# A change to a kernel

A Trainium2 kernel in Tile. Each change is traced through the code before it is run; then its result is given, and at the end why.

## The inputs

From the reference program:

~~~python
D_MODEL = 1024
BATCH = 1
SEQ = 2048
DEPTH = 1
DEC_BATCH = 8
DEC_SEQ = 4
PAST_LEN = 8192
PAGE_SIZE = 128
HEAD_DIM = 64
N_HEADS = 8
N_KV_HEADS = 2
GROUP = N_HEADS // N_KV_HEADS
ATTN_DIM = N_HEADS * HEAD_DIM
KV_DIM = N_KV_HEADS * HEAD_DIM
WINDOW = 128
BLOCK = WINDOW
ROPE_THETA = 500000.0
ROPE_DIM = HEAD_DIM // 4
CONV_DIM = D_MODEL // 2
CONV_WIDTH = 31
FFN_DIM = -(-8 * D_MODEL // (3 * 256)) * 256
RMS_EPS = 1e-6
LN_EPS = 1e-5
NEG_INF = -1e30
IN_SIZES = (ATTN_DIM, KV_DIM, KV_DIM, CONV_DIM, CONV_DIM, D_MODEL, D_MODEL)
IN_COLS = sum(IN_SIZES)
IN_SPLITS = tuple(int(s) for s in np.cumsum(IN_SIZES)[:-1])
kernel_name = "hybrid_conformer_conv_swa_sink_decoder_step"
_first_inputs = setup_inputs
_narrow_inputs = setup_inputs
~~~

The reference program's inputs, by name, type and shape:

~~~text
x_prompt: float32 [1, 2048, 1024]
x_sample: float32 [8, 4, 1024]
state_k_win: float32 [1, 8, 128, 2, 64]
state_v_win: float32 [1, 8, 128, 2, 64]
state_conv: float32 [1, 8, 30, 512]
c_prompt: float32 [1, 1024]
c_sample: float32 [8, 1024]
norm1_g: float32 [1, 1024]
norm2_g: float32 [1, 1024]
w_ada: float32 [1, 1024, 6144]
b_ada: float32 [1, 6144]
w_in: float32 [1, 1024, 3840]
sinks: float32 [1, 8]
w_attn_o: float32 [1, 512, 1024]
conv_w: float32 [1, 31, 512]
conv_b: float32 [1, 512]
conv_ln_g: float32 [1, 512]
conv_ln_b: float32 [1, 512]
w_conv_o: float32 [1, 512, 1024]
w_out: float32 [1, 1024, 1024]
w_ffn_in: float32 [1, 1024, 5632]
w_ffn_out: float32 [1, 2816, 1024]
final_norm_g: float32 [1024]
~~~

## The kernel

This version passes the check below. Parts that the changes do not touch are left out, as marked.

~~~python
from functools import partial
from contextlib import ExitStack
import numpy as np
import concourse.bass as bass
import concourse.tile as tile
from concourse import mybir
from concourse._compat import with_exitstack
F32 = mybir.dt.float32
F32R = mybir.dt.float32r
AF = mybir.ActivationFunctionType
ALU = mybir.AluOpType
AX = mybir.AxisListType
D = 1024
T = 2048
NB_S = 8
S_LEN = 4
NS = NB_S * S_LEN
# ... lines 18 to 20 left out
CD = 512
CW = 31
FF = 2816
KD = D // 128
KC = CD // 128
# ... lines 26 to 30 left out
GROUPS = [
    dict(t0=0, np=1024, w=1024, chunks=[(0, 512), (512, 512)]),
    dict(t0=1024, np=1024, w=1056, chunks=[(0, 352), (352, 352), (704, 352)]),
]
SLOT = 1056
VROWS = [("b_ada", 48), ("norm1_g", 8), ("norm2_g", 8), ("conv_b", 4), ("conv_ln_g", 4), ("conv_ln_b", 4)]
def host_constants():
# ... lines 38 to 66 left out
    return dict(cs=cs, mask=mask, smask=sm, ident=np.eye(128, dtype=f))
# ... lines 68 to 94 left out
    n = free_size(rhs)
    if rhs.dtype == F32:
        return 4 * max(n, 128) / 2.4
    return max(n, 256) / 2.4 + 2.6
class Builder:
    def __init__(self, ctx, tc, a, o):
        self.tc, self.nc, self.a, self.o = tc, tc.nc, a, o
        self.V = Timed(self.nc.vector, dve_cost)
# ... lines 103 to 109 stand in the diff
        self.small = ctx.enter_context(tc.tile_pool(name="small", bufs=2))
        self.pmm = ctx.enter_context(tc.tile_pool(name="pmm", bufs=4, space=P))
        self.pss = ctx.enter_context(tc.tile_pool(name="pss", bufs=2, space=P))
        self.ptt = ctx.enter_context(tc.tile_pool(name="ptt", bufs=2, space=P))
        self.xT_d = [[self.dram(f"xT{g}_{f}", (128, GROUPS[g]["w"])) for f in range(KD)] for g in range(2)]
        self.gate_d = [[self.dram(f"gate{g}_{m}", (128, GROUPS[g]["w"])) for m in range(16)] for g in range(2)]
        self.tasks = []
        self.soon = []
        self.task_t = 0.0
        self.task_dt = 4700
        self.bg = []
        self.plan = []
        self.raws, self.units = [], []
    def dram(self, name, shape):
        return self.nc.dram_tensor(name, shape, F32, kind="Internal").ap()
    def slot(self, name, w=SLOT, dt=F32):
        return self.big.tile([128, w], dt, tag="s", name=name)
    def tmp(self, name, w=512, dt=F32):
        return self.tmpp.tile([128, w], dt, tag="tmp", name=name)
    def mm(self):
        return self.pmm.tile([128, 512], F32, tag="mm", name="mm")
    def ps(self):
        return self.pss.tile([128, 512], F32, tag="ps", name="ps")
    def pt(self):
        return self.ptt.tile([128, 512], F32, tag="pt", name="pt")
    def add_unit(self, key, fill):
        self.plan.append((key, fill))
    def w_dma(self):
        i = len(self.raws)
        if i < self.n_boot:
            raw = self.slot("wr0", 1024)
# ... lines 141 to 143 left out
        self.raws.append(raw)
    def w_conv(self):
        i = len(self.units)
        raw = self.raws[i]
        if i in self.boot_direct:
            self.raws[i] = None
            self.units.append((raw, None))
            return
        if i in self.boot_ada:
            hi, lo = self.slot("bh", 1024, F32R), self.slot("bl", 1024, F32R)
        else:
            hi = self.wpp.tile([128, 1024], F32R, tag="wh", name="wh")
            lo = self.wpp.tile([128, 1024], F32R, tag="wl", name="wl")
        self.nc.scalar.activation(out=hi, in_=raw, func=AF.Copy)
        eng = self.V if i in self.boot_ada else self.nc.gpsimd
        eng.tensor_tensor(out=lo, in0=raw, in1=hi.bitcast(F32), op=ALU.subtract)
        self.raws[i] = None
        self.units.append((hi, lo))
    NBUF = 4
    def raw_to(self, n):
        while len(self.raws) < n:
            self.w_dma()
    def conv_to(self, n):
        while len(self.units) < n:
            self.w_conv()
    def w_prefetch(self):
# ... lines 170 to 172 left out
        while True:
            nu = len(self.units)
            if len(self.raws) < min(n, nu + 2):
# ... lines 176 to 293 left out
        self.V.t = max(self.V.t, self.T.t - lag)
# ... lines 295 to 310 left out
        self.V.t = self.T.t
# ... lines 312 to 314 left out
    def gemm(self, ps, cw, terms, hi_first=False):
# ... lines 316 to 323 left out
    def gemm_tile(self, unit, act, c0, cw, nk=8, mo=0, hi_first=False):
        wh = unit[0].rearrange("p (k m) -> p k m", k=nk)
        wl = unit[1].rearrange("p (k m) -> p k m", k=nk)
        ps = self.mm()
# ... lines 328 to 331 left out
    def gemm_group(self, keys, act, g, evac, hi_first=False, ready=None):
        units = [self.w_next(k) for k in keys]
        evs = [evac(k) for k in keys]
        chunks = GROUPS[g]["chunks"]
        for n, (c0, cw) in enumerate(chunks):
            while ready is not None and ready() < c0 + cw:
                self.step(self.bg)
            for u, ev in zip(units, evs):
# ... lines 340 to 342 left out
                if n == len(chunks) - 1:
                    self.w_done()
    def sample_cols(self, g, c0, cw):
        if g == 1 and c0 + cw == GROUPS[1]["w"]:
# ... lines 347 to 352 left out
    def params_load(self):
        nc, a = self.nc, self.a
        crow = self.crow = self.slot("crow", 1024)
        nc.sync.dma_start(out=crow[0:1], in_=a["c_prompt"])
        nc.sync.dma_start(out=crow[1:9], in_=a["c_sample"])
        self.ident = self.const.tile([128, 128], F32, name="ident")
        nc.sync.dma_start(out=self.ident, in_=a["ident"])
    def params(self):
# ... lines 361 to 370 left out
        self.uh = c.tile([128, KC, CW - 1], F32, name="uh")
        self.V.memset(self.uh, 0.0)
        ps = self.pt()
        for k in range(KD):
            self.T.transpose(ps[:, k * 9:k * 9 + 9], crow[:9, k * 128:k * 128 + 128], self.ident[:9, :9])
# ... lines 376 to 380 left out
        self.V.tensor_tensor(out=self.cs2[:, :, 9:], in0=cT[:, :, :9], in1=self.cs2[:, :, :9].bitcast(F32), op=ALU.subtract)
        self.mods = {n: c.tile([128, KD, 9], F32, name=f"mod_{n}") for n in self.MODN}
    def vec_load(self):
        nc, a, c = self.nc, self.a, self.const
        rows = self.vrows = self.slot("vrows", 128)
# ... lines 386 to 392 left out
    def vec_turn(self):
        r0 = sum(n for _, n in VROWS)
        rows, self.vrows = self.vrows, None
        ps = self.pt()
        self.T.transpose(ps[:, :r0], rows[:r0, :], self.ident[:r0, :r0])
        self.V.tensor_copy(self.vec, ps[:, :r0])
    def params2(self):
        nc, a, c = self.nc, self.a, self.const
        self.cw = c.tile([128, KC, CW], F32, name="cw")
        wr = self.slot("cwr", CD)
        nc.sync.dma_start(out=wr[:CW], in_=a["conv_w"][0])
        ps = self.pt()
        for i in range(KC):
            self.T.transpose(ps[:, i * CW:(i + 1) * CW], wr[:CW, i * 128:i * 128 + 128], self.ident[:CW, :CW])
        self.V.tensor_copy(self.cw.rearrange("p i w -> p (i w)"), ps[:, :KC * CW])
# ... lines 408 to 412 left out
        self.sink_s = c.tile([128, 2], F32, name="sink_s")
        for v in range(2):
            for j in range(4):
                nc.sync.dma_start(out=self.sink_s[j * 32:j * 32 + 32, v:v + 1],
                                  in_=a["sinks"][0, v * 4 + j:v * 4 + j + 1].partition_broadcast(32))
        self.kg = c.tile([128, 128 + SLOT], F32, name="kg")
        nc.gpsimd.memset(self.kg[:, :128], 0.0)
# ... lines 420 to 426 stand in the diff
        r = self.voff[name] + i
        return self.vec[:, r:r + 1]
    MODN = ("B1", "A1", "G1", "B2", "A2", "G2")
    def ada_unit(self, q, u):
        nc = self.nc
        w = self.w_next(("ada", q, u))
        wh, wl = (t and t.rearrange("p (k m) -> p k m", k=2) for t in w)
        if u == 0:
            self.ada_flush()
            self.ada_ps = self.mm()
        ps = self.ada_ps
        for k in range(2):
            first, last = u == 0 and k == 0, u == 3 and k == 1
            if wl is None:
                self.T.matmul(ps[:18], self.cT[:, 2 * u + k], wh[:, k], start=first, stop=last)
                continue
            c = self.cs2[:, 2 * u + k, :]
            self.T.matmul(ps[:18], c, wh[:, k], start=first, stop=False)
            self.T.matmul(ps[:18], c, wl[:, k], start=False, stop=last)
# ... lines 446 to 449 left out
        row = self.tmp("arow")
        self.V.tensor_copy(row[:18], ps[:18])
        def tail():
            pt = ps
            for i in range(4):
                self.T.transpose(pt[:, i * 18:i * 18 + 18], row[:18, i * 128:i * 128 + 128], self.ident[:18, :18])
            n, f0 = self.MODN[q // 2], (q % 2) * 4
            dst = self.mods[n][:, f0:f0 + 4]
            p3 = pt[:, :72].rearrange("p (f b) -> p f b", f=4)
            r = self.voff["b_ada"] + q * 4
            self.V.tensor_tensor(out=dst, in0=p3[:, :, 9:], in1=self.vec[:, r:r + 4].unsqueeze(2).to_broadcast([128, 4, 9]), op=ALU.add)
            self.V.tensor_tensor(out=dst, in0=p3[:, :, :9], in1=dst, op=ALU.add)
            if n[0] == "A":
                r = self.voff["norm%s_g" % n[1]] + f0
                self.V.scalar_tensor_tensor(out=dst, in0=dst, scalar=1.0, in1=self.vec[:, r:r + 4].unsqueeze(2).to_broadcast([128, 4, 9]),
                                            op0=ALU.add, op1=ALU.mult)
        self.ada_tail = tail
    def ada_flush(self):
        if self.ada_tail is not None:
            self.ada_tail()
            self.ada_tail = None
    def ada_next(self):
        while self.used < len(self.plan) and self.plan[self.used][0][0] == "ada":
            self.ada_unit(*self.plan[self.used][0][1:])
    def tok_tiles(self, g, c0, cw):
        out = []
        c = c0
        while c < c0 + cw:
            w = min(128, c0 + cw - c)
            out.append((c, w))
            c += w
        return out
    def x_cols(self, g, c0, w):
        if c0 >= 1024:
            return self.a["x_sample"].rearrange("b t d -> (b t) d")[c0 - 1024:c0 - 1024 + w]
        t0 = GROUPS[g]["t0"] + c0
        return self.a["x_prompt"][0, t0:t0 + w]
    def x_load(self, g, c0, cw):
        out = []
        for c, w in self.tok_tiles(g, c0, cw):
            xt = self.slot("xt", 1024)
            self.nc.sync.dma_start(out=xt[:w], in_=self.x_cols(g, c, w))
            out.append((c, w, xt))
        return out
    def x_block(self, g, c0, cw, tiles, ss, keep, squares=True, act=False):
        nc = self.nc
        nf = min(KD, 512 // cw)
        for n, f0 in enumerate(range(0, KD, nf)):
            ps = self.mm() if squares is None and n % 4 > 1 else self.pt()
            for f in range(f0, f0 + nf):
                for c, w, xt in tiles:
                    o = (f - f0) * cw + c - c0
                    self.T.transpose(ps[:, o:o + w], xt[:w, f * 128:f * 128 + 128], self.ident[:w, :w])
            dst = keep[f0] if keep is not None else self.tmp("xst")[:, :nf * cw]
            if n % 2 or act:
                nc.scalar.activation(out=dst, in_=ps[:, :nf * cw], func=AF.Copy)
# ... lines 506 to 516 left out
    def x_squares(self, tiles, ss, vector=False):
# ... lines 518 to 530 left out
        self.V.tensor_tensor(out=s, in0=s, in1=ss[:, 1, t0:t0 + n], op=ALU.add)
        self.V.tensor_scalar(out=s, in0=s, scalar1=1.0 / D, scalar2=RMS_EPS, op0=ALU.mult, op1=ALU.add)
        self.nc.gpsimd.tensor_tensor(out=s, in0=s, in1=self.mhalf.to_broadcast([128, n]), op=ALU.pow)
    def x_second(self):
        ss = self.ss1
        blocks = [(i * 256, 256) for i in range(4)] + [(1024, NS)]
        tiles = self.x_load(1, *blocks[0])
        yield None
        for i, (c0, cw) in enumerate(blocks):
# ... lines 540 to 557 left out
        ps = self.ps()
# ... lines 559 to 571 left out
        self.V.scalar_tensor_tensor(out=t[:, :pw], in0=x[:, :pw], scalar=self.mods[A][:, f, 0:1], in1=rb[:, :pw],
                                    op0=ALU.mult, op1=ALU.mult)
# ... lines 574 to 599 left out
    def h_chunk(self, g, keep, rb, c0, cw, fs=range(KD)):
        for f in fs:
            if self.h[f] is None:
                self.h[f] = (self.slot("hh", dt=F32R), self.slot("hl", dt=F32R))
            xv = keep[f] if keep is not None else self.x_fetch()
# ... lines 605 to 608 left out
    def x_fetch(self, n=1):
        while self.x_order and len(self.xs) < 3 + n:
            f, c0, cw = self.x_order.pop(0)
            t = self.tmp("xx")
            self.nc.scalar.dma_start(out=t[:, :cw], in_=self.xT_d[1][f][:, c0:c0 + cw])
            self.xs.append(t[:, :cw])
        return self.xs.pop(0) if n else None
    def h_second(self):
        rbs = []
        self.x_order = [(f, c0, cw) for c0, cw in GROUPS[1]["chunks"] for f in range(KD)]
        self.xs = []
        self.x_fetch(0)
        for c0, cw in GROUPS[1]["chunks"]:
            toks = [(c, min(128 - c % 128, c0 + cw - c)) for c in range(c0, c0 + cw) if c == c0 or c % 128 == 0]
            dg = self.tmp("dg")
            for c, w in toks:
                p0 = c % 128
                self.V.tensor_scalar(out=dg[:, c - c0:c - c0 + w], in0=self.ident[:, p0:p0 + w],
# ... lines 627 to 631 left out
            rbs.append(dg)
        while not self.h2_free:
            yield None
        for i, (c0, cw) in enumerate(GROUPS[1]["chunks"]):
# ... lines 636 to 638 left out
    def in_evac(self, key):
        nc = self.nc
        kind, g, i = key
        W = GROUPS[g]["w"]
        if kind == "gb":
            sg = self.sg = self.slot("sg")
            def evac(ps, c0, cw):
                nc.scalar.activation(out=sg[:, c0:c0 + cw], in_=ps[:, :cw], func=AF.Sigmoid)
        elif kind == "ga":
            sg = self.sg
            u = self.u[i] = self.slot(f"u{i}", CW - 1 + 1024)
            self.V.tensor_copy(u[:, :CW - 1], self.uh[:, i])
            def evac(ps, c0, cw):
                pw, smp = self.sample_cols(g, c0, cw)
                self.V.tensor_tensor(out=u[:, CW - 1 + c0:CW - 1 + c0 + pw], in0=ps[:, :pw], in1=sg[:, c0:c0 + pw], op=ALU.mult)
                if smp:
                    self.V.tensor_tensor(out=self.us[:, i], in0=ps[:, pw:cw], in1=sg[:, c0 + pw:c0 + cw], op=ALU.mult)
        elif kind in "kvq":
            if kind == "k":
                self.cs = [self.slot("cosT"), self.slot("sinT")]
                t0 = GROUPS[g]["t0"]
                for s in range(2):
                    nc.sync.dma_start(out=self.cs[s][:, :W], in_=self.a["cs"][s][:, t0:t0 + W])
                self.sw = [self.slot(f"sw{s}") for s in range(2)]
                for s in self.sw:
                    nc.gpsimd.memset(s, 0.0)
                if g == 1:
                    nc.scalar.activation(out=self.kg[:, :128], in_=self.kg[:, 1024:1152], func=AF.Copy)
                dst = self.kg[:, 128:128 + W]
            elif kind == "v":
                dst = self.vT = self.slot("vT")
            else:
                dst = self.slot(f"q{i}")
                self.q.append(dst)
            def evac(ps, c0, cw):
                nc.scalar.activation(out=dst[:, c0:c0 + cw], in_=ps[:, :cw], func=AF.Copy)
        else:
            def evac(ps, c0, cw):
                st = self.tmp("gst")
                nc.scalar.activation(out=st[:, :cw], in_=ps[:, :cw], func=AF.Copy)
                nc.scalar.dma_start(out=self.gate_d[g][i][:, c0:c0 + cw], in_=st[:, :cw])
        return evac
    def in_done(self, key):
        nc = self.nc
        kind, g, i = key
# ... lines 684 to 691 stand in the diff
            self.rope(self.kg[:, 128:128 + W], self.sw[0], W)
        elif kind == "q":
            then = (lambda: self.tasks.append(self.attn_gen(g))) if i == 3 else None
            self.rope(self.q[i][:, :W], self.sw[(i + 1) % 2], W, then)
            if i == 3:
                self.cs = self.sw = None
    def mixer_in(self, g, skip=0):
        order = self.in_order(g)[skip:]
        if g == 1:
            self.boot_state(g)
            self.tasks += self.finals
            self.task_dt = 4000
            self.gemm_group(order[:3], self.h, g, self.in_evac, True, lambda: self.h_ready)
            for key in order[:3]:
                self.in_done(key)
            order = order[3:]
        for key in order:
# ... lines 709 to 715 stand in the diff
            if key == ("gate", g, 14):
                self.gate_start(g)
            self.ada_next()
        self.h = None
    def boot_state(self, g):
        self.q = []
        self.u = [None] * KC
        self.u_ready = [False] * KC
    def rope(self, x, sw, W, then=None):
# ... lines 725 to 730 left out
        def rest():
# ... lines 732 to 734 left out
            self.V.tensor_tensor(out=x[:80], in0=x[:80], in1=sw[:80, :W], op=ALU.add)
            if then is not None:
                yield None
                then()
        self.soon.append(rest())
    def hist_raws(self):
        raws = [self.tmp("hraw") for _ in range(2)]
        for r in range(2):
            self.nc.sync.dma_start(out=raws[r][:120], in_=self.a["state_conv"][0, r * 4:r * 4 + 4].rearrange("b t c -> (b t) c"))
        return raws
    def hist_load(self, raws):
        hist = [self.slot(f"hist{i}", 2 * NB_S * 34).rearrange("p (i b t) -> p i b t", i=2, b=NB_S) for i in range(2)]
        def fill():
            for r in range(2):
                ps = self.pt()
                for i in range(KC):
                    self.T.transpose(ps[:, i * 120:i * 120 + 120], raws[r][:120, i * 128:i * 128 + 128], self.ident[:120, :120])
                for i in range(KC):
                    self.V.tensor_copy(hist[i // 2][:, i % 2, r * 4:r * 4 + 4, :CW - 1],
                                       ps[:, i * 120:i * 120 + 120].rearrange("p (b t) -> p b t", t=CW - 1))
                raws[r] = None
                yield None
            for i in range(KC):
                self.V.tensor_copy(hist[i // 2][:, i % 2, :, CW - 1:], self.bview(self.us[:, i]))
        return hist, fill()
    def conv_state_out(self):
        nc, o = self.nc, self.o
        ps = self.pt()
        for i in range(KC):
# ... lines 764 to 783 stand in the diff
                if w == 0:
# ... lines 785 to 799 stand in the diff
            hist = self.hist_load(raws)
            yield from hist[1]
            hist = hist[0]
            for i in range(KC):
                for b in (0, 4):
                    v = hist[i // 2][:, i % 2, b:b + 4]
                    win = bass.AP(tensor=v.tensor, offset=v.offset, ap=[v.ap[0], (34, 4), (1, S_LEN), (1, CW)])
                    pr = self.tmp("cpr", 16 * CW).rearrange("p (b t w) -> p b t w", t=S_LEN, w=CW)
                    self.V.tensor_tensor(out=pr, in0=win, in1=self.cw[:, i].unsqueeze(1).unsqueeze(1).to_broadcast([128, 4, S_LEN, CW]),
                                         op=ALU.mult)
                    ds = dw[i][:, 1024 + b * S_LEN:1040 + b * S_LEN]
                    self.V.tensor_reduce(out=self.bview(ds), in_=pr, op=ALU.add, axis=AX.X)
                    self.V.tensor_scalar(out=ds, in0=ds, scalar1=self.v("conv_b", i), scalar2=None, op0=ALU.add)
                    yield 0
            hist = None
        sm = self.slot("csum")
        self.V.tensor_tensor(out=sm[:, :W], in0=dw[0][:, :W], in1=dw[1][:, :W], op=ALU.add)
        yield 0
        for i in (2, 3):
            self.V.tensor_tensor(out=sm[:, :W], in0=sm[:, :W], in1=dw[i][:, :W], op=ALU.add)
            yield 0
        yield None
        for c0, cw in chunks:
            s = slice(c0, c0 + cw)
            ps = self.ps()
            self.T.matmul(ps[:, :cw], self.ones, sm[:, s], start=True, stop=True)
            for i in range(KC):
                self.V.scalar_tensor_tensor(out=dw[i][:, s], in0=ps[:, :cw], scalar=-1.0 / CD, in1=dw[i][:, s],
                                            op0=ALU.mult, op1=ALU.add)
                if i == 0:
                    nc.scalar.activation(out=sm[:, s], in_=dw[0][:, s], func=AF.Square)
            yield 0
            for i in range(1, KC):
                sq = self.tmp("csq")
                nc.scalar.activation(out=sq[:, :cw], in_=dw[i][:, s], func=AF.Square)
                self.V.tensor_tensor(out=sm[:, s], in0=sm[:, s], in1=sq[:, :cw], op=ALU.add)
            yield None
        for c0, cw in chunks:
            yield None
            ps = yield from self.rstd_bcast(g, sm, c0, cw, self.mean_c, LN_EPS)
            for i in range(KC):
                self.V.tensor_tensor(out=dw[i][:, c0:c0 + cw], in0=dw[i][:, c0:c0 + cw], in1=ps[:, :cw], op=ALU.mult)
        for i in range(KC):
            nc.scalar.activation(out=dw[i][:, :W], in_=dw[i][:, :W], func=AF.Silu, scale=self.v("conv_ln_g", i), bias=self.v("conv_ln_b", i))
        sm = None
        self.cv = []
        while self.h is not None:
            yield None
        for i in range(KC):
            self.cv.append(self.split(dw[i], W, "c"))
            dw[i] = None
            yield 0
    def rstd_bcast(self, g, sm, c0, cw, ones, eps):
# ... lines 853 to 855 left out
        ps = self.ps()
# ... lines 857 to 861 left out
        full = sum(1 for _, w in toks if w == 128)
        if full:
            self.V.tensor_scalar(out=vs[:, :full], in0=ps[:, :full], scalar1=eps, scalar2=None, op0=ALU.add)
        if full < n:
            w = toks[-1][1]
            self.V.tensor_scalar(out=vs[:w, full:n], in0=ps[:w, full:n], scalar1=eps, scalar2=None, op0=ALU.add)
        nc.gpsimd.tensor_tensor(out=vs[:, :n], in0=vs[:, :n], in1=self.mhalf.to_broadcast([128, n]), op=ALU.pow)
# ... lines 869 to 881 stand in the diff
        self.T.transpose(ps[:, :128], self.vT[:, n * 128:n * 128 + 128], self.ident)
        self.vz_write(self.vz[i], ps[:, :128])
        if g == 1 and n == 7:
            st = self.tmp("vst", 128)
            self.V.tensor_copy(st, ps[:, :128])
            nc.sync.dma_start(out=self.o["v_win_prompt"][0, 0].rearrange("t v d -> t (v d)"), in_=st)
    ROWS = (slice(0, 64), slice(64, 128))
    def k_stack(self, n, bi):
        nc, R = self.nc, self.ROWS
        src = self.kg[:, (n + 1) * 128:(n + 2) * 128]
        half = (bi + 1) % 2
        for kv in range(2):
            for r in range(2):
                nc.scalar.activation(out=self.kh[R[r], kv, half], in_=src[R[kv]], func=AF.Copy)
            nc.gpsimd.tensor_tensor(out=self.kl[R[kv], half], in0=src[R[kv]], in1=self.kh[R[kv], kv, half].bitcast(F32), op=ALU.subtract)
    def q_stack(self, n, kv):
        nc, r, o = self.nc, self.ROWS[kv], self.ROWS[1 - kv]
        qs = self.tmp("qst", dt=F32R).rearrange("p (j t) -> p j t", j=4)
        for j in range(4):
            src = self.q[j][r, n * 128:n * 128 + 128]
            nc.scalar.activation(out=qs[r, j], in_=src, func=AF.Copy)
            nc.gpsimd.tensor_tensor(out=qs[o, j], in0=src, in1=qs[r, j].bitcast(F32), op=ALU.subtract)
        return qs
    def attn_scores(self, qs, kv, mask):
        nc = self.nc
        r = self.ROWS[kv]
# ... lines 908 to 911 left out
        for jp in range(2):
            ps = self.ps()
            p = self.tmp("p")
            P += [p[:, :256], p[:, 256:]]
            for e in range(2):
                j = jp * 2 + e
                out = ps[:, e * 256:e * 256 + 256]
                self.T.matmul(out, qs[:, j], self.kh[:, kv].rearrange("p h t -> p (h t)"), start=True, stop=False)
                self.T.matmul(out, qs[r, j], self.kl[r].rearrange("p h t -> p (h t)"), start=False, stop=True)
            for e in range(2):
                j = jp * 2 + e
                self.V.tensor_tensor_reduce(out=P[j], in0=ps[:, e * 256:e * 256 + 256], in1=mask,
                                               scale=1.0, scalar=-3e38, op0=ALU.add, op1=ALU.max, accum_out=mx[:, j:j + 1])
        sink = self.sink[:, kv * 4:kv * 4 + 4]
        self.V.scalar_tensor_tensor(out=mx, in0=mx, scalar=0.125, in1=sink, op0=ALU.mult, op1=ALU.max)
        self.V.tensor_tensor(out=es, in0=sink, in1=mx, op=ALU.subtract)
        self.V.tensor_scalar(out=mx, in0=mx, scalar1=-1.0, scalar2=None, op0=ALU.mult)
# ... lines 929 to 932 left out
    def attn_normalise(self, st):
        nc = self.nc
        P, den, es = st
        self.V.tensor_tensor(out=den, in0=den, in1=es, op=ALU.add)
        self.V.reciprocal(out=den, in_=den)
        for j in range(4):
            nc.gpsimd.tensor_scalar(out=P[j], in0=P[j], scalar1=den[:, j:j + 1], scalar2=0.0, op0=ALU.mult, op1=ALU.add)
    def attn_transpose(self, st):
        nc = self.nc
        out = []
        for s in range(2):
            ps = self.pt()
            for j in range(4):
                self.T.transpose(ps[:, j * 128:j * 128 + 128], st[0][j][:, s * 128:s * 128 + 128], self.ident)
            hi, lo = self.tmp("pth", dt=F32R), self.tmp("ptl", dt=F32R)
            nc.scalar.activation(out=hi, in_=ps, func=AF.Copy)
# ... lines 949 to 962 stand in the diff
            ps = self.pt()
            self.T.transpose(ps[:, :128], self.kg[:, 1024:1152], self.ident)
            st = self.tmp("kst", 128)
            self.V.tensor_copy(st, ps[:, :128])
            nc.sync.dma_start(out=self.o["k_win_prompt"][0, 0].rearrange("t v d -> t (v d)"), in_=st)
            yield 0
        prev = None
        self.kh = self.tmp("kh", dt=F32R).rearrange("p (v h t) -> p v h t", v=2, h=2)
        self.kl = self.tmp("kl", 256, dt=F32R).rearrange("p (h t) -> p h t", h=2)
        self.k_stack(-1, g * 8 - 1)
        self.k_stack(0, g * 8)
        qs = [self.q_stack(0, kv) for kv in range(2)]
# ... lines 975 to 987 stand in the diff
            if bi == 0:
                mask = self.tmp("mask0", 256)
                nc.sync.dma_start(out=mask, in_=self.a["mask"][1])
            if prev:
                pv_first()
            cur = dict(n=n, bi=bi)
            s0 = self.attn_scores(qs[0], 0, mask)
            yield 0
            self.attn_normalise(s0)
            if prev:
# ... lines 998 to 1001 left out
            self.v_block(g, n, (bi + 1) % 3)
            qs = None
            yield 0
            cur["p0"] = self.attn_transpose(s0)
            s0 = None
            prev = cur
            if n < 7:
                self.k_stack(n + 1, bi + 1)
                qs = [self.q_stack(n + 1, kv) for kv in range(2)]
# ... lines 1011 to 1015 left out
        prev = cur = None
# ... lines 1017 to 1020 left out
        W = GROUPS[g]["w"]
        self.av = []
        for j in range(4):
            self.av.append(self.split(self.q[j], W, "a"))
            self.q[j] = None
            yield 0
    def sample_attn(self):
        nc, a, o = self.nc, self.a, self.o
        kn = self.slot("kn", 1024)
        nc.sync.dma_start(out=kn.rearrange("p (b c) -> p b c", b=NB_S), in_=a["state_k_win"][0].rearrange("b s v d -> s b (v d)"))
        qs = self.tmp("qs", 128)
        for j in range(4):
            self.V.tensor_copy(qs[:, j * 32:j * 32 + 32], self.q[j][:, 1024:1056])
        kb = self.slot("kb", 1024)
        yield 0
        for half in range(2):
            ps = self.pt()
            for b in range(4):
                self.T.transpose(ps[:, b * 128:b * 128 + 128], kn[:, (half * 4 + b) * 128:(half * 4 + b) * 128 + 128], self.ident)
            self.V.tensor_copy(kb[:, half * 512:half * 512 + 512], ps)
        kn = None
        vn = self.slot("vn", 1024)
# ... lines 1043 to 1045 left out
        for c0, cw in ((0, 512), (512, 512), (1024, NS)):
            masks.append(self.tmp("smask"))
            nc.sync.dma_start(out=masks[-1][:, :cw], in_=a["smask"][:, c0:c0 + cw])
        for name, src in (("k", self.kg[:, 1152:1184]), ("v", self.vT[:, 1024:1056])):
            ps = self.pt()
            self.T.transpose(ps[:NS, :128], src, self.ident)
            st = self.small.tile([NS, 128], F32, tag=name + "new", name=name + "new", bufs=1)
            self.V.tensor_copy(st, ps[:NS, :128])
            dst = o[f"{name}_win_sample"][0].rearrange("b s v d -> b s (v d)")
            for b in range(NB_S):
                nc.sync.dma_start(out=dst[b, WIN - S_LEN:], in_=st[b * S_LEN:(b + 1) * S_LEN])
            nc.sync.dma_start(out=dst[:, :WIN - S_LEN], in_=a[f"state_{name}_win"][0].rearrange("b s v d -> b s (v d)")[:, S_LEN:])
        vnew = st
        yield 0
        acc = self.mm()
        for kv in range(2):
            r = slice(kv * 64, kv * 64 + 64)
            sc = self.slot("sc")
            mx = self.small.tile([128, 8], F32, tag="smx", name="smx", bufs=1)
# ... lines 1065 to 1085 left out
            for part in range(3):
# ... lines 1087 to 1098 left out
                hi, lo = self.tmp("pth", dt=F32R), self.tmp("ptl", dt=F32R)
# ... lines 1100 to 1106 left out
                for b in range(nb):
                    c = slice(b * 128, b * 128 + 128)
                    first = kv == 0 and part == 0 and b == 0
                    last = kv == 1 and part == 2
# ... lines 1111 to 1116 left out
    def split(self, src, W, name, eng=None):
        nc = self.nc
        hi, lo = self.slot(name + "h", dt=F32R), self.slot(name + "l", dt=F32R)
# ... lines 1120 to 1139 left out
    def mixer_out(self, g):
        nc, G = self.nc, GROUPS[g]
        W, chunks = G["w"], G["chunks"]
# ... lines 1143 to 1163 left out
        for m in range(8):
            if m % 2 == 0:
                wu = self.w_next(("co", g, m // 2))
            hi, lo = self.slot("mh", dt=F32R), self.slot("ml", dt=F32R)
# ... lines 1168 to 1218 left out
        for c0, cw in chunks:
# ... lines 1220 to 1231 left out
    def residual(self, g, ps, x2, Gn, m, c0, cw):
# ... lines 1233 to 1235 left out
        self.V.scalar_tensor_tensor(out=xs, in0=ps[:, :pw], scalar=self.mods[Gn][:, m, 0:1], in1=xs, op0=ALU.mult, op1=ALU.add)
        if smp:
            t = self.small.tile([128, NS], F32, tag="rs", name="rs")
            self.V.tensor_tensor(out=self.bview(t), in0=self.bview(ps[:, pw:cw]), in1=self.bvec(self.mods[Gn], m), op=ALU.mult)
            self.V.tensor_tensor(out=x2[:, c0 + pw:c0 + cw], in0=x2[:, c0 + pw:c0 + cw], in1=t, op=ALU.add)
    def norm2(self, g):
        chunks = GROUPS[g]["chunks"]
        for c0, cw in chunks:
# ... lines 1244 to 1246 left out
            for f in range(KD):
                if self.m_free and not ts:
                    break
                ts.append(self.scaled(g, self.x2[f][:, c0:c0 + cw], rb, "A2", f, c0, cw))
                yield 0
            if self.h2 is None:
                self.h2 = [None] * KD
            for f in range(KD):
                while f > 1 and not self.m_free:
                    yield None
                if self.h2[f] is None:
                    self.h2[f] = (self.slot("h2h", dt=F32R), self.slot("h2l", dt=F32R))
# ... lines 1259 to 1267 left out
    def ffn_group(self, fs, g, h, act, hi_first=False):
        nc = self.nc
        sgs = {}
        def evac(key):
            kind, _, f = key
            if kind == "fg":
                sgs[f] = {}
                def ev(ps, c0, cw):
                    sg = sgs[f][c0] = self.tmp("fsg")
                    nc.scalar.activation(out=sg[:, :cw], in_=ps[:, :cw], func=AF.Silu)
            else:
                hi, lo = self.slot("fh", dt=F32R), self.slot("fl", dt=F32R)
                act[f] = (hi, lo)
                def ev(ps, c0, cw):
                    sg = sgs[f].pop(c0)[:, :cw]
                    self.V.tensor_tensor(out=sg, in0=ps[:, :cw], in1=sg, op=ALU.mult)
                    nc.scalar.activation(out=hi[:, c0:c0 + cw], in_=sg, func=AF.Copy)
                    nc.gpsimd.tensor_tensor(out=lo[:, c0:c0 + cw], in0=sg, in1=hi[:, c0:c0 + cw].bitcast(F32), op=ALU.subtract)
# ... lines 1286 to 1291 left out
    def ffn(self, g, tail):
        nc, G = self.nc, GROUPS[g]
        chunks = G["chunks"]
        while self.h2_ready < chunks[0][0] + chunks[0][1]:
# ... lines 1296 to 1299 left out
        for step, key in enumerate(order):
            if step < 2:
                continue
            if key[0] == "G1":
                if g == 0 and key[1] == KF - 1:
                    self.h, self.h_ready, self.h2_free = [None] * KD, 0, False
                    self.bg.append(self.h_second())
                self.ffn_group((key[1],), g, self.h2, act)
            else:
# ... lines 1309 to 1322 stand in the diff
                        self.gemm(ps, cw, [(w[0][:, s], w[1][:, s], act[f][0][:, c0:c0 + cw], act[f][1][:, c0:c0 + cw])
                                           for f, w in zip(fs, ws)])
                        self.residual(g, ps, self.x2[m], "G2", m, c0, cw)
                        self.pump(*((500, 1500) if last else ()))
                    if last:
                        (self.tasks if g == 1 else self.finals).append(self.final(g, c0, cw, self.x2))
                self.w_done(2)
                for f in fs:
                    del act[f]
# ... lines 1332 to 1338 stand in the diff
            for i in range(2):
                for f in range(4):
                    self.T.transpose(ps[i][:w, f * 128:f * 128 + 128], x2[i * 4 + f][:, c:c + w], self.ident)
                nc.scalar.activation(out=ys[i][:w], in_=ps[i][:w], func=AF.Square, accum_out=ss[:w, i:i + 1])
            self.V.tensor_tensor(out=ss[:w, 0:1], in0=ss[:w, 0:1], in1=ss[:w, 1:2], op=ALU.add)
# ... lines 1344 to 1362 stand in the diff
                self.V.scalar_tensor_tensor(out=y[:w], in0=ps[i][:w], scalar=ss[:w, 0:1], in1=self.gf[:w, s], op0=ALU.mult, op1=ALU.mult)
            t0 = GROUPS[g]["t0"] + c
            k = min(w, 1024 - c)
            if k > 0:
                nc.sync.dma_start(out=self.o["y_prompt"][0, t0:t0 + k, s], in_=y[:k])
            if k < w:
                k = max(k, 0)
                nc.sync.dma_start(out=ysam[c + k - 1024:c + w - 1024, s], in_=y[k:w])
    def boot(self):
        nc = self.nc
        (c0, cw), (c1, _) = GROUPS[0]["chunks"]
# ... lines 1374 to 1384 left out
        def halves():
            pair = [self.slot(f"xT{f}", 1024) for f in range(KD // 2)]
# ... lines 1387 to 1411 left out
        pss = [self.mm() for _ in range(2)]
# ... lines 1413 to 1427 left out
        wu.append(self.w_next(order[2]))
# ... lines 1429 to 1431 left out
        pss.append(self.mm())
# ... lines 1433 to 1436 left out
        wu.append(self.w_next(order[3]))
# ... lines 1438 to 1440 left out
        next(xb)
        next(hc)
# ... lines 1443 to 1493 left out
        self.fin = None
# ... lines 1495 to 1541 left out
~~~

## The check

Each version is built for the chip and then run in the instruction-level simulator with its race detector on. The run must end, and the outputs must be finite and agree with the reference within bounds. A version can fail by a data race, a semaphore race, a deadlock, NaN or inf, wrong values, a read of memory that it has not written, or a refusal by the build. The simulator fills memory that was never written with NaN and refuses most reads of bytes that still belong to an earlier tile. Tile gives a tile its slot at its first write; tiles of one tag take their slots in the order in which the code first writes them, while other ready work may be reordered; a deadlock over slots is found when the kernel is built.

## Change 1, to the kernel above

~~~diff
--- before.py
+++ after.py
@@ -103,7 +103,7 @@
         self.T = Timed(self.nc.tensor, pe_cost)
         P = bass.MemoryType.PSUM
         self.big = ctx.enter_context(tc.tile_pool(name="big", bufs=30))
-        self.tmpp = ctx.enter_context(tc.tile_pool(name="tmpp", bufs=12))
+        self.tmpp = ctx.enter_context(tc.tile_pool(name="tmpp", bufs=13))
         self.wrp = ctx.enter_context(tc.tile_pool(name="wrp", bufs=2))
         self.wpp = ctx.enter_context(tc.tile_pool(name="wpp", bufs=4))
         self.const = ctx.enter_context(tc.tile_pool(name="const", bufs=1))
@@ -420,7 +420,7 @@
         self.us = c.tile([128, KC, NS], F32, name="us")
         self.vz = []
         for i in range(3):
-            t = c.tile([128, 2, 3, 64], F32R, name=f"vz{i}")
+            t = c.tile([128, 2, 2, 64], F32R, name=f"vz{i}")
             nc.gpsimd.memset(t.bitcast(F32), 0.0)
             self.vz.append(t)
     def v(self, name, i):
@@ -684,8 +684,7 @@
         W = GROUPS[g]["w"]
         if kind == "ga":
             self.u_ready[i] = True
-            if g == 0:
-                self.V.tensor_copy(self.uh[:, i], self.u[i][:, 1024:1024 + CW - 1])
+            self.V.tensor_copy(self.uh[:, i], self.u[i][:, 1024:1024 + CW - 1])
             if i == 0:
                 self.bg.append(self.conv_gen(g))
         elif kind == "k":
@@ -709,7 +708,6 @@
             if key[0] == "k":
                 while self.tasks:
                     self.step(self.tasks)
-                self.flush_final()
                 self.task_dt = 4700
             self.gemm_group([key], self.h, g, self.in_evac)
             self.in_done(key)
@@ -764,20 +762,21 @@
             self.T.transpose(ps[:NS, i * 128:i * 128 + 128], self.us[:, i], self.ident)
         st = self.tmp("cst")
         nc.scalar.activation(out=st[:NS], in_=ps[:NS], func=AF.Copy)
+        ps = self.pt()
+        for i in range(KC):
+            self.T.transpose(ps[:CW - 1, i * 128:i * 128 + 128], self.uh[:, i], self.ident)
+        su = self.tmp("csu")
+        nc.scalar.activation(out=su[:CW - 1], in_=ps[:CW - 1], func=AF.Copy)
+        nc.sync.dma_start(out=o["conv_prompt"][0, 0], in_=su[:CW - 1])
         for b in range(NB_S):
             nc.sync.dma_start(out=o["conv_sample"][0, b, CW - 1 - S_LEN:], in_=st[b * S_LEN:(b + 1) * S_LEN])
         nc.sync.dma_start(out=o["conv_sample"][0, :, :CW - 1 - S_LEN], in_=self.a["state_conv"][0, :, S_LEN:])
     def conv_gen(self, g):
         nc, G = self.nc, GROUPS[g]
         W, chunks = G["w"], G["chunks"]
-        dw = []
-        for i in range(KC):
-            d = self.slot(f"dw{i}")
-            dw.append(d)
-            while not self.u_ready[i]:
-                yield None
-            if g == 1 and i == KC - 1:
-                raws = self.hist_raws()
+        dw = [None] * KC
+        def taps(i):
+            d = dw[i] = self.slot(f"dw{i}")
             for w in range(CW):
                 src = self.u[i][:, w:w + 1024]
                 cw = self.cw[:, i, w:w + 1]
@@ -785,15 +784,25 @@
                     self.V.tensor_scalar(out=d[:, :1024], in0=src, scalar1=cw, scalar2=self.v("conv_b", i), op0=ALU.mult, op1=ALU.add)
                 else:
                     self.V.scalar_tensor_tensor(out=d[:, :1024], in0=src, scalar=cw, in1=d[:, :1024], op0=ALU.mult, op1=ALU.add)
+                yield 0
+            self.u[i] = None
+        chains = {}
+        waiting = list(range(KC))
+        while waiting or chains:
+            while waiting and len(chains) < (1 if waiting[0] < 2 else 2) and self.u_ready[waiting[0]]:
+                i = waiting.pop(0)
+                chains[i] = taps(i)
+                if g == 1 and i == KC - 1:
+                    raws = self.hist_raws()
+            for i in list(chains):
+                if next(chains[i], None) is None:
+                    del chains[i]
+                    continue
+                if len(chains) == 1:
                     self.V.t += 125
                 yield 0
-            if g == 1:
-                ps = self.pt()
-                st = self.tmp("cst", 128)
-                self.T.transpose(ps[:CW - 1, :128], self.u[i][:, 1024:1024 + CW - 1], self.ident)
-                nc.scalar.activation(out=st[:CW - 1], in_=ps[:CW - 1, :128], func=AF.Copy)
-                nc.sync.dma_start(out=self.o["conv_prompt"][0, 0][:, i * 128:i * 128 + 128], in_=st[:CW - 1])
-            self.u[i] = None
+            if not chains:
+                yield None
         if g == 1:
             self.conv_state_out()
             yield None
@@ -869,13 +878,11 @@
         dg = self.diag(vs, 0, toks)
         yield None
         return self.diag_bcast(dg, toks)
-    def vz_write(self, z, src, w=128):
-        nc = self.nc
-        src = src.rearrange("p (v d) -> p v d", v=2)
-        nc.scalar.activation(out=z[:w, 0, 0:3:2], in_=src, func=AF.Copy)
-        self.V.tensor_tensor(out=z[:w, 1, 0:3:2], in0=src, in1=z[:w, 0, 0:3:2].bitcast(F32), op=ALU.subtract)
-    def vz_read(self, z, hl, kv, w=128):
-        return z[:w, hl, kv:kv + 2].rearrange("p a d -> p (a d)")
+    def vz_write(self, z, src):
+        for v in range(2):
+            x, hi = src[:, v * 64:v * 64 + 64], z[:, v, v]
+            self.nc.scalar.activation(out=hi, in_=x, func=AF.Copy)
+            self.V.tensor_tensor(out=z[:, v, 1 - v], in0=x, in1=hi.bitcast(F32), op=ALU.subtract)
     def v_block(self, g, n, i):
         nc = self.nc
         ps = self.pt()
@@ -949,14 +956,16 @@
             self.V.tensor_tensor(out=lo, in0=ps, in1=hi.bitcast(F32), op=ALU.subtract)
             out.append((hi, lo))
         return out
-    def attn_pv(self, o, bi, kv, pt):
-        nc = self.nc
+    def attn_pv(self, bi, kv, pt, parts):
+        nc = self.nc
+        o = self.mm()
         for s, (hi, lo) in enumerate(pt):
-            z = self.vz[(bi + (s + bi) % 2) % 3]
-            zh, zl = self.vz_read(z, 0, kv), self.vz_read(z, 1, kv)
-            self.T.matmul(o, zh, hi, start=(kv == 0 and s == 0), stop=False)
-            self.T.matmul(o, zh, lo, start=False, stop=False)
-            self.T.matmul(o, zl, hi, start=False, stop=(kv == 1 and s == 1))
+            z = self.vz[(bi + (s + bi) % 2) % 3][:, kv].rearrange("p a d -> p (a d)")
+            self.T.matmul(o, z, hi, start=(s == 0), stop=False)
+            self.T.matmul(o, z, lo, start=False, stop=(s == 1))
+        R = self.ROWS
+        for t, r in zip(parts, (R[kv], R[1 - kv])):
+            nc.scalar.activation(out=t[R[kv]], in_=o[r], func=AF.Copy)
     def attn_gen(self, g):
         nc = self.nc
         if g == 1:
@@ -975,13 +984,14 @@
         yield 0
         def pv_first():
             prev["p1"] = self.attn_transpose(prev.pop("s1"))
-            prev["o"] = self.mm()
-            self.attn_pv(prev["o"], prev["bi"], 0, prev.pop("p0"))
+            prev["o"] = self.tmp("oa"), self.tmp("ob")
+            self.attn_pv(prev["bi"], 0, prev.pop("p0"), prev["o"])
         def pv_second():
-            n, o = prev["n"], prev["o"]
-            self.attn_pv(o, prev["bi"], 1, prev.pop("p1"))
+            n, (oa, ob) = prev["n"], prev["o"]
+            self.attn_pv(prev["bi"], 1, prev.pop("p1"), (oa, ob))
             for j in range(4):
-                nc.scalar.activation(out=self.q[j][:, n * 128:n * 128 + 128], in_=o[:, j * 128:j * 128 + 128], func=AF.Copy)
+                s = slice(j * 128, j * 128 + 128)
+                nc.gpsimd.tensor_tensor(out=self.q[j][:, n * 128:n * 128 + 128], in0=oa[:, s], in1=ob[:, s], op=ALU.add)
         for n in range(8):
             bi = g * 8 + n
             mask = self.mask[:, 128:] if bi % 2 else self.mask[:, :256]
@@ -1309,14 +1319,14 @@
                 p = key[1]
                 last = step == len(order) - 1
                 if last:
-                    self.task_dt = 1200
+                    self.task_dt = 3200
                     self.h2 = None
                     self.h2_free = True
                     self.gf = self.slot("gf", 1024)
                     nc.sync.dma_start(out=self.gf, in_=self.a["final_norm_g"].partition_broadcast(128))
                 fs = (2 * p, 2 * p + 1)
                 ws = [self.w_next(("fo", g, f)) for f in fs]
-                for c0, cw in chunks:
+                for c0, cw in (chunks[2:] + chunks[:2] if last and g == 1 else chunks):
                     for m in range(8):
                         ps = self.mm()
                         s = slice(m * 128, m * 128 + 128)
@@ -1332,7 +1342,7 @@
     def final(self, g, c0, cw, x2):
         nc = self.nc
         for c, w in self.tok_tiles(g, c0, cw):
-            end = c + w == GROUPS[1]["w"]
+            end = g == 1 and c + w == GROUPS[1]["chunks"][1][0] + GROUPS[1]["chunks"][1][1]
             ps = (self.mm(), self.mm()) if end else (self.ps(), self.pt())
             ss = self.small.tile([128, 2], F32, tag="fs", name="fs")
             ys = [self.tmp("y"), self.tmp("y")]
@@ -1344,19 +1354,21 @@
             self.V.tensor_scalar(out=ss[:w, 0:1], in0=ss[:w, 0:1], scalar1=1.0 / D, scalar2=RMS_EPS, op0=ALU.mult, op1=ALU.add)
             nc.gpsimd.tensor_tensor(out=ss[:w, 0:1], in0=ss[:w, 0:1], in1=self.mhalf[:w], op=ALU.pow)
             self.flush_final()
-            self.fin = partial(self.final_out, g, c, w, ps, ss, ys)
+            self.fin = partial(self.final_out, g, c, w, ps, ss, ys, end)
             ps = ss = ys = None
+            if g == 0:
+                self.flush_final()
             yield 0
     def flush_final(self):
         if self.fin is not None:
             self.fin()
             self.fin = None
-    def final_out(self, g, c, w, ps, ss, ys):
+    def final_out(self, g, c, w, ps, ss, ys, last):
         nc = self.nc
         ysam = self.o["y_sample"].rearrange("b t d -> (b t) d")
         for i in range(2):
             y, s = ys[i], slice(i * 512, i * 512 + 512)
-            if g == 0:
+            if g == 0 or i == 0 and not last:
                 nc.scalar.activation(out=y[:w], in_=ps[i][:w], func=AF.Copy, scale=ss[:w, 0:1])
                 nc.gpsimd.tensor_tensor(out=y[:w], in0=y[:w], in1=self.gf[:w, s], op=ALU.mult)
             else:
~~~

### Trace

1. The hunks, in order.
- H1: `tmpp` bufs 12 to 13, tag "tmp".
- H2: `vz` tiles [128,2,3,64] to [128,2,2,64], F32R.
- H3: the `uh` copy from `u[i][:, 1024:1054]` now runs for g=1 too.
- H4: `flush_final()` at key "k" removed.
- H5: `conv_state_out` transposes `uh` into a second `pt`, copies to "csu", one DMA to `conv_prompt`. `conv_gen` interleaves up to two tap chains; its per-i `conv_prompt` output goes.
- H6: `vz_write` has a new layout and loses `w`; `vz_read` removed.
- H7: `attn_pv` takes its own `mm` tile per kv, four matmuls, two ScalarE copies into `parts`.
- H8: tmp tiles "oa", "ob"; GpSimd adds them into `q[j]`.
- H9: `task_dt` 3200; chunk order rotated for the last step of g=1.
- H10: `end` redefined; g=0 flushes at once; `final_out` takes the ScalarE/GpSimd path for some g=1 halves.

2. H1 and H2, space. A tmp slot is 512×4 = 2048 bytes per partition, so H1 adds 2048. Each `vz` shrinks from 2×3×64×4 = 1536 to 1024 bytes, 1536 in all. Net growth is 512 bytes. Known pools: big 30×4224 = 126720, tmpp 13×2048 = 26624, wpp 2×4×4096 = 32768, together 186112. `wrp`, `const` and `small` are largely left out, so the total cannot be formed.

3. H3. Does the g=1 copy destroy history still needed? `in_evac` reads `self.V.tensor_copy(u[:, :CW - 1], self.uh[:, i])` before the gemm of key ("ga",1,i); `in_done` overwrites `uh[:, i]` after it, same column block. Columns 1024..1053 of `u` hold tokens 994..1023, written by `evac`: for g=1 the last chunk has c0=704, pw=320, reaching column 30+1024 = 1054. Is `self.u[i]` already None? `taps` sets it None only after `u_ready[i]` and 31 steps, and `u_ready[i] = True` is the line just above the copy. The read is of live, written bytes.

4. H5, `conv_state_out`. It is called after the chain loop, which ends only when all four `u_ready` were set, so all four `uh` copies are traced. The input `uh[:, i]` is [128,30], the output `ps[:30, i*128:+128]`, columns 0..511 of one bank. Nothing accumulates. `su[:30]` is [30,512] and matches `conv_prompt[0,0]`, 30 rows by CD. The two `pt` tiles are each released by their own ScalarE copy.

5. H5, the chain loop. With `waiting[0]` 0 or 1 the limit is one chain: 0 runs alone, then 1 starts. Then `waiting[0]` = 2 lifts the limit, so 2 may join 1, and 3 joins when 1 ends. `taps` yields 0 for each of 31 taps; `next(..., None) is None` is true only on exhaustion, since 0 is not None. Each chain writes its own `d` with w=0 first. `raws` is bound when i=3 starts, before `hist_load(raws)`. First writes of tag "s" come in the order dw0..dw3, as allocated.

6. H6 and H2, layout. For v=0, hi goes to `z[:,0,0]`, lo to `z[:,0,1]`; for v=1, hi to `z[:,1,1]`, lo to `z[:,1,0]`. All four blocks are written by `v_block`. The ScalarE copy and VectorE subtract each take one PSUM input. For bi=0 the buffer of the previous block holds the memset zeros: s=0 reads `vz[0]`, zeros, s=1 reads `vz[1]`, which `v_block(g, 0, 1)` writes. The index expression is unchanged.

7. H6, other callers. The old signatures carry `w=128`, yet the printed callers never pass `w`. `sample_attn` keeps `vnew = st` of 32 rows and has a PV part of which lines 1087 to 1098, 1100 to 1106 and 1111 to 1116 are left out. Whether those lines call `vz_read` or `vz_write(..., w)` cannot be read from the print; the diff has no hunk there, and no finding rests on it.

8. H7, values. For kv=0, lhsT is [128 keys, (hi|lo)], so rows 0..63 of `o` get Vh·(Ph+Pl) and rows 64..127 get Vl·(Ph+Pl), summed over s=0,1. `start` is set on the first of four matmuls only, `stop` on the last; the tile is a fresh bank. For kv=1 the rows swap: 0..63 low part, 64..127 high part. The copies: kv=0 gives `oa[0:64] = o[0:64]`, `ob[0:64] = o[64:128]`; kv=1 gives `oa[64:128] = o[64:128]`, `ob[64:128] = o[0:64]`. So oa+ob is the head output on rows R[kv], the layout the old code produced, plus the small Vl·Pl term.

9. H7, legality. The copy `ob[0:64] <- o[64:128]` shifts partitions by 64 on ScalarE from PSUM, 64 partitions on each side, both through dim 0 with starts 0 and 64. The Trainium skill does not say whether ScalarE may shift start partitions for a PSUM source; `k_stack` shifts by 64 from SBUF. The output is fp32 in SBUF. This remains a small open point.

10. H8. GpSimd reads `oa`, `ob` in SBUF, both starting at partition 0, never PSUM. Both halves of both tiles are written before the add: rows 0..63 in `pv_first`, rows 64..127 in `pv_second`. `q[j]` block n was read by `q_stack(n, ·)` in the earlier trip, and Tile orders the overwrite after that read.

11. H8, slots of "tmp". At `pv_first` in trip n≥1 these are live: kh, kl, qs×2, p0 (4 tiles), s1's P (2), which makes 10. Transposing s1 adds four tiles while the two P tiles free after the fourth pair of transposes: 12 after it, with up to 13 or 14 in between, as before the change. The new `oa` and `ob` are written after the four matmuls that read p0, whose release needs only an `mm` bank, so p0's four slots free first: 12−4+2 = 10. Scores add 2 while `qs[0]` frees after its last score matmul, before the second is written, giving 11; p1 frees at `pv_second`. Correcting the 14: both P tiles are read by the s=1 transposes before pth/ptl of s=1 are written, so the peak is 10+2 = 12, then 12 again. Net of the old count, the scores phase grows by 2 against one added slot, reaching 11 of 13. Concurrent tmp users (gst, hraw×2 held longer or shorter) depend on pumping lines left out.

12. H4 and H10. For g=0, `flush_final()` follows the assignment at once, so `self.fin` is never pending at key "k"; the removed flush had nothing left to do. For g=1, the rotated order is (704,352), (0,352), (352,352). `end` needs c+w = 704: tiles of the last chunk are (352,128), (480,128), (608,96), and the third matches. It is the last tile traced and takes two `mm` banks. Other tiles hold one `ps` and one `pt` until the next tile's flush, two of each pool at most. The condition parses as `g == 0 or (i == 0 and not last)`; that path scales by `ss` on ScalarE from PSUM and multiplies by `gf` on GpSimd in SBUF, the same product. Tile (960,96) still splits k=64 prompt rows and 32 sample rows. The closing flush of g=1 is left out.

13. Weighing. No printed line yields a certain fault. The riskiest new access is the GpSimd read of `oa`/`ob`, closed by `for t, r in zip(parts, (R[kv], R[1 - kv]))` running for both kv before the add. Open risks, in order: an unseen user of the removed `vz_read` (build error), a slot deadlock on "tmp", SBUF space. The forecast is a pass.

Verdict before the run: it passes the check (chance of passing: 66 in 100).

### Result

The version deadlocked.

~~~text
DeadlockException: Deadlock detected!
Tile csu_13392 (needed by I-13393, InstActivation from kernel.py::769) is waiting for a slot of tag 'tmp' of pool 'tmpp' (bufs=13); all of that tag's slots are held by cst_13385, hraw_12124, hraw_12125, kh_11656, kl_11657, p_13237, p_13245, pth_13343, pth_13352, ptl_13344, ptl_13353, qst_13362, qst_13371.
Tile pt_13441 (needed by I-13442, InstMatmult from kernel.py::75) is waiting for a slot of tag 'pt' (without tag= or offset=, a tile's tag is its name) of pool 'ptt' (bufs=2); all of that tag's slots are held by pt_13387, pt_13432.
If the tiles on a line above must be live at the same time, raise bufs= for their tag or give some of them another tag.
  line 1550, in kernel: with tile.TileContext(nc) as tc:
~~~

## Trying a fix

The 'tmp' line shows all 13 slots held while `csu_13392` waits at its first write, a ScalarE copy. The holders are `kh`, `kl`, two `qst`, two `p` and four `pth`/`ptl` of attention (10), two `hraw`, and `cst_13385`. H5's `su = self.tmp("csu")` asks for a fourteenth before the `conv_sample` DMAs that drain `cst` are traced; `csu`'s own DMA precedes them on the same queue. `hraw` frees only in `hist_load`, also later. The 'pt' line follows: `pt_13387` is likely the `uh` transposes awaiting that copy, and `pt_13432` and `pt_13441` likely `hist_load`'s pair. The repair can stage `uh` without another slot. Reusing `st` after its DMAs does so; one more buffer would spend unknown space.

~~~diff
--- before.py
+++ after.py
@@ -766,9 +766,8 @@
         for i in range(KC):
             self.T.transpose(ps[:CW - 1, i * 128:i * 128 + 128], self.uh[:, i], self.ident)
-        su = self.tmp("csu")
-        nc.scalar.activation(out=su[:CW - 1], in_=ps[:CW - 1], func=AF.Copy)
-        nc.sync.dma_start(out=o["conv_prompt"][0, 0], in_=su[:CW - 1])
         for b in range(NB_S):
             nc.sync.dma_start(out=o["conv_sample"][0, b, CW - 1 - S_LEN:], in_=st[b * S_LEN:(b + 1) * S_LEN])
+        nc.scalar.activation(out=st[:CW - 1], in_=ps[:CW - 1], func=AF.Copy)
+        nc.sync.dma_start(out=o["conv_prompt"][0, 0], in_=st[:CW - 1])
         nc.sync.dma_start(out=o["conv_sample"][0, :, :CW - 1 - S_LEN], in_=self.a["state_conv"][0, :, S_LEN:])
     def conv_gen(self, g):
~~~

`cst` already owns a slot, so the second copy needs none: it waits for the eight DMAs that read `st`, then frees its `pt` tile. The overwrite of rows 0 to 29 is ordered after those reads by Tile. Space is unchanged. The remaining risk is a later wait on 'tmp', where attention reaches 12 of 13 beside `cpr` and other temporaries, and an unseen caller or closing flush in left-out lines. Chance of passing: 77 in 100.

The patched version passed the check.

The run confirms that a fourteenth 'tmp' tile was the fault; the patched version was not run on a chip. The patch cures it: no second slot is asked for. The copy into `st` now waits for the eight DMAs that read `st`, and its `pt` tile is held until that copy. The try's pairing of `pt_13432` and `pt_13441` with `hist_load` does not fit the message: the four transposes of `hist_load` into its first `pt` tile are the only readers of `hraw_12124`, and that tile is still held. The pair fits `attn_transpose` of `s1` in `pv_first`, which has the same nine-id spacing and reads the two `p` tiles held: its first `pth`, whose write must come before `pt_13432` is free, stands behind `csu` in the tag. No hunk was tested alone.

## Why change 1 failed

Three things decide together: the rule that the check states, that a tile gets its slot at its first write, in code order within a tag; that in this kernel the DMAs that read `cst` stay behind `csu`'s own DMA on their queue; and that the transposes which would let the two `p` tiles go wait for a `pt` slot, while `pt_13387` waits for the copy into `csu` and `pt_13432` for a `pth` behind `csu` in the tag. A tile whose readers are traced behind a newcomer of its own tag, and are held behind it on their queue, may therefore keep the slot that the newcomer needs.

Before the change, `conv_state_out` traced the DMAs that read `cst` without asking for another "tmp" slot first, so nothing stood between that tile and its release.

On a chip. The build stops while the instructions are being ordered, so no program exists and nothing reaches a chip.

The trace in hindsight. Step 4 closed with "The two `pt` tiles are each released by their own ScalarE copy", assuming the copy into `csu` finds a slot.

Step 11 counted ten attention tiles correctly but never added `cst` or `csu`, and left "hraw×2 held longer or shorter" to lines not printed. The printed code fixes part of that: `hist_raws()` precedes `conv_state_out()`, and `hist_load(raws)` follows it. That gives four tiles beside attention's ten; only whether they coincide depends on lines left out. The step's 12 is a figure for attention alone, not for the tag. Its words that the release of p0 "needs only an `mm` bank" do not hold either: `pv_first` traces the transposes of `s1` before the matmuls that read p0, and the message lists the four `pth`/`ptl` tiles as held with a wait for 'pt' and none for 'mm'.

Step 13 listed a slot deadlock on "tmp" only second among its open risks and named the read of `oa`/`ob` as the riskiest access. Neither tile is among the holders, and the patched version keeps them. It also keeps `vz_read` removed and the partition-shifted copy, so the build accepts both; the chip is not run.

To carry over. When a change adds a tile to a tag shared by interleaved generators, add each generator's live tiles at that point, not only those of the largest user, and compare the sum with `bufs`. A larger sum is a deadlock only where no holder can be released before the new tile's first write. Check also whether the new tile's first write is what frees a PSUM tile, or precedes the readers of another tile of the same tag.
